# A change to a kernel

A Trainium2 kernel in raw Bass. Each change is traced through the code before it is run; then its result is given, and at the end why.

## The inputs

From the reference program:

~~~python
D_MODEL = 1024
BATCH = 1
SEQ = 1024
DEPTH = 1
DEC_BATCH = 8
DEC_SEQ = 1
PAST_LEN = 1024
PAGE_SIZE = 128
CHUNK = 128
A_GROUPS = 8
A_GROUP_DIM = 64
A_WIDTH = A_GROUPS * A_GROUP_DIM
HEAD_DIM = 64
HEADS_PER_GROUP = 4
DILATION_GROUPS = ((128, 1), (512, 4), (2048, 16))
N_DGROUPS = len(DILATION_GROUPS)
B_QK_WIDTH = N_DGROUPS * HEADS_PER_GROUP * HEAD_DIM
B_OUT_WIDTH = HEADS_PER_GROUP * HEAD_DIM
ROPE_THETA = 10000.0
IN_SPLITS = (A_WIDTH, 2 * A_WIDTH, 2 * A_WIDTH + B_QK_WIDTH, 2 * A_WIDTH + 2 * B_QK_WIDTH,
             2 * A_WIDTH + 3 * B_QK_WIDTH, 2 * A_WIDTH + 3 * B_QK_WIDTH + D_MODEL)
IN_WIDTH = 2 * A_WIDTH + 3 * B_QK_WIDTH + 2 * D_MODEL
N_EXPERT_GROUPS = 4
EXPERTS_PER_GROUP = 8
N_EXPERTS = N_EXPERT_GROUPS * EXPERTS_PER_GROUP
TOP_K = 2
D_EXPERT = 512
MOE_BLOCK = 128
EPS = 1e-6
kernel_name = 'gated_gmlp_dilated_swa_hiermoe_step'
~~~

The reference program's inputs, by name, type and shape:

~~~text
x_prompt: float32 [1, 1024, 1024]
x_sample: float32 [8, 1, 1024]
cache_kv_g0: float32 [1, 8, 128, 2, 4, 64]
cache_kv_g1: float32 [1, 8, 512, 2, 4, 64]
cache_kv_g2: float32 [1, 8, 1024, 2, 4, 64]
norm1_g: float32 [1, 1024]
w_in: float32 [1, 1024, 5376]
b_in: float32 [1, 5376]
a_ln_g: float32 [1, 512]
a_ln_b: float32 [1, 512]
w_spatial: float32 [1, 8, 128, 128]
b_spatial: float32 [1, 8, 128]
w_a_proj: float32 [1, 512, 1024]
w_b_proj: float32 [1, 256, 1024]
w_o: float32 [1, 1024, 1024]
norm2_g: float32 [1, 1024]
w_group_router: float32 [1, 1024, 4]
b_group_router: float32 [1, 4]
w_expert_router: float32 [1, 1024, 32]
b_expert_router: float32 [1, 32]
w_gate: float32 [1, 32, 1024, 512]
w_up: float32 [1, 32, 1024, 512]
w_down: float32 [1, 32, 512, 1024]
final_norm_g: float32 [1024]
~~~

## The kernel

This version passes the check below. Parts that the changes do not touch are left out, as marked.

~~~python
from contextlib import ExitStack, contextmanager
import numpy as np
import concourse.bass as bass
from concourse import mybir
from concourse.alu_op_type import AluOpType as ALU
ACT = mybir.ActivationFunctionType
F32 = mybir.dt.float32
F32R = mybir.dt.float32r
I32 = mybir.dt.int32
X = mybir.AxisListType.X
P = 128
D = 1024
KD = D // P
SEQ = 1024
NS = 8
TOK = SEQ + NS
NT = SEQ // P
TILES = NT + 1
PAST = 1024
# ... lines 20 to 30 left out
NEG = -1.0e30
NE = 32
# ... lines 33 to 40 stand in the diff
AR = HW + 2 * H
COL_U, COL_VA, COL_Q, COL_K, COL_V = 0, AW, 2 * AW, 2 * AW + NG * HW, 2 * AW + 2 * NG * HW
# ... lines 43 to 55 left out
TC = 344
# ... lines 57 to 102 left out
def build(nc, a, out):
    ctx = ExitStack()
    with ctx:
# ... lines 106 to 109 left out
        def sem_b(name):
            return ctx.enter_context(nc.semaphore(name))
# ... lines 112 to 119 left out
        h2_d = scratch("moe_input", (TOK, D))
        ys_d = scratch("expert_rows", (2 * TOK, D))
        base = (nc.sbuf_base + 63) // 64 * 64
        top = nc.sbuf_usable_end
        class Region:
            def __init__(self, at, end=top):
                self.at, self.end = at, end
            def __call__(self, name, shape, dt=F32):
                size = int(np.prod(shape[1:])) * 4
                t = nc.alloc_sbuf_tensor_at(name, shape, dt, offset=self.at)
                self.at += (size + 31) // 32 * 32
                assert self.at <= self.end, (name, self.at, self.end)
                return t
        keep = Region(base)
# ... lines 134 to 141 stand in the diff
        ss = keep("square_sums", [P, TILES])
        rstd = keep("rstd", [P, TILES])
        hh_at = keep.at
# ... lines 145 to 147 left out
        raw_at = r0.at
# ... lines 149 to 151 left out
        r1_at = r0.at
        psum = ctx.enter_context(nc.psum_tensor("psum", [P, 8, 512], F32))
        def bank(i):
            return psum[:, i, :]
        def chain_of(eng, s):
            n = [0]
            def link(ins):
                n[0] += 1
                ins.then_inc(s, 1)
                eng.wait_ge(s, n[0])
# ... lines 162 to 264 left out
        with nc.Block() as block:
# ... lines 266 to 378 left out
            def _(act):
                def h_hi(t):
                    r = rows(t)
                    act.wait_ge(s_hT, t + 1)
                    for half in range(2):
                        src = bank(3 + 2 * (t % 2) + half).rearrange("p (k q) -> p k q", k=4)[:, :, 0:r]
# ... lines 385 to 401 left out
                def split_hi(c):
                    act.wait_ge(s_w[c % 2], 16 * (c // 2 + 1))
                    if c >= 2:
                        act.wait_ge(s_pj, FIRST_STEP[c - 1])
                    nc.scalar.activation(wh[:, c % 2].rearrange("p k n -> p (k n)"),
                                         raw[:, c % 2].rearrange("p k n -> p (k n)"),
                                         ACT.Copy).then_inc(s_wh, 1)
# ... lines 409 to 462 left out
                def split_lo(c):
                    dve.wait_ge(s_wh, c + 1)
                    nc.vector.tensor_tensor(wl[:, c % 2].rearrange("p k n -> p (k n)"),
                                            raw[:, c % 2].rearrange("p k n -> p (k n)"),
                                            wh[:, c % 2].rearrange("p k n -> p (k n)").bitcast(F32),
                                            ALU.subtract).then_inc(s_wl, 1)
# ... lines 469 to 839 left out
        with nc.Block() as block:
# ... lines 841 to 935 left out
            def _(act):
# ... lines 937 to 989 left out
                for s, (u, n, j) in enumerate(GS):
# ... lines 991 to 995 left out
                    x_ = gl[u % 2][:, n, j * TC:(j + 1) * TC]
# ... lines 997 to 999 left out
            def _(dve):
# ... lines 1001 to 1017 left out
                for t in range(TILES):
                    r = rows(t)
                    cols = slice(t * P, t * P + r)
# ... lines 1021 to 1063 left out
                def combine(t):
# ... lines 1065 to 1104 left out
                    else:
                        link(red)
                        vs = new[:].rearrange("p (g w) c -> p g w c", g=NG)
                        for g in range(NG):
# ... lines 1109 to 1111 left out
                            add = nc.vector.tensor_tensor(ocm[0:NS, :], ocm[0:NS, :], vs[:, g, 2, :], ALU.add)
# ... lines 1113 to 1115 left out
                for t in range(TILES + 1):
# ... lines 1117 to 1128 left out
                    if t:
                        r = rows(t - 1)
                        cols = slice((t - 1) * P, (t - 1) * P + r)
# ... lines 1132 to 1145 left out
                for s, (u, n, j) in enumerate(GS):
# ... lines 1147 to 1151 left out
                    x_ = gl[u % 2][:, n, j * TC:(j + 1) * TC]
# ... lines 1153 to 1164 left out
            def _(pe):
# ... lines 1166 to 1222 left out
                for s, (u, n, j) in enumerate(GS):
# ... lines 1224 to 1231 left out
                    xh, xl = (sah, sal) if u % 2 == 0 else (oh_, ol_)
# ... lines 1233 to 1249 left out
        xo = r5w("x_rows", [P, 2, D])
        jk5 = r5w("square_junk2", [P, D])
        g2row = r5w("norm2_row", [P, D])
# ... lines 1253 to 1260 stand in the diff
        ramp = rc("ramps", [P, 4 + NE + 2 * NBMAX + 1 + P])
        valid = rc("valid", [P, TILES])
        num = rc("assignment_numbers", [P, 2, 2 * TILES])
        gmx = rc("group_max", [P, TILES])
        v12 = rc("top_values", [P, 2, TILES])
# ... lines 1266 to 1273 stand in the diff
        rw = Region(wraw_at, wraw_at + 2 * 2048 * 4)
        oh = rw("chosen_onehots", [P, 2, TILES, NE])
        msk = rw("chosen", [P, TILES, NE])
        msum = rw("chosen_so_far", [P, TILES, NE])
        ohp = rw("place_onehot", [P, 2, TILES, P])
        w4 = rw("group_match", [P, 4])
        pen = rw("group_penalty", [P, 4])
        em = rw("expert_logits", [P, NE])
        wmt = rw("weighted_match", [P, NE])
# ... lines 1283 to 1307 stand in the diff
        s_mth = sem_b("merged_hi_ready")
        s_mtl = sem_b("merged_lo_ready")
        s_wop = sem_b("w_o_products")
# ... lines 1311 to 1330 left out
        s_tm = sem_b("slot_table_products")
# ... lines 1332 to 1353 stand in the diff
        BY_DVE = [t for t in ORDER if t not in BY_PE]
# ... lines 1355 to 1359 left out
        s_sw = sem_b("silu_table_loaded")
# ... lines 1361 to 1363 left out
        r8 = Region(hh_at, r1_at)
        y1 = r8("first_rows", [P, TILES, D])
# ... lines 1366 to 1372 stand in the diff
        def summed(t):
# ... lines 1374 to 1387 left out
        s_gf = sem_b("final_gain_in")
# ... lines 1389 to 1411 stand in the diff
        def expert_of(eng, b):
            if isinstance(b, int) and b == 0:
                return 0
            return eng.value_load(blk[0:1, 0, bass.ds(b, 1)], min_val=0, max_val=NE - 1)
        @contextmanager
        def if_fresh(eng, b):
            if isinstance(b, int) and b == 0:
                yield
            else:
# ... lines 1421 to 1437 stand in the diff
            @block.sync
            def _(sp):
# ... lines 1440 to 1454 left out
                sp.dma_start(cbef[:], a["c_before"]).then_inc(s_fc, 16)
                sp.dma_start(cone[:], a["c_ones"]).then_inc(s_fc, 16)
                sp.dma_start(ramp[:], a["c_ramp"].partition_broadcast(P)).then_inc(s_fc, 16)
                sp.dma_start(valid[:], a["c_valid"]).then_inc(s_fc, 16)
                sp.dma_start(num[:], a["c_number"].rearrange("p c k t -> p c (k t)")).then_inc(s_fc, 16)
                for t in range(TILES):
                    r = rows(t)
# ... lines 1462 to 1495 stand in the diff
                for t in ORDER:
                    r = rows(t)
                    sp.dma_start(y1[0:r, t, :], ys_d[t * P:t * P + r]).then_inc(s_fi[t], 16)
                    sp.dma_start(y2[0:r, t, :], ys_d[TOK + t * P:TOK + t * P + r]).then_inc(s_fi[t], 16)
                for i, t in enumerate(ORDER):
                    sp.wait_ge(s_fo, i + 1)
                    sp.dma_start(y_rows[t], y2[0:rows(t), t, :]).then_inc(s_out, 16)
# ... lines 1503 to 1552 stand in the diff
                def tile_hi(t):
                    r = rows(t)
                    if t >= 2:
                        act.wait_ge(s_wop, t - 1)
                    nc.scalar.copy(mth[:, t % 2, :, 0:r], mrg[:, :, token_cols(t)]).then_inc(s_mth, 1)
# ... lines 1558 to 1575 left out
                for t in range(TILES):
# ... lines 1577 to 1581 left out
                    else:
# ... lines 1583 to 1645 stand in the diff
                for i, t in enumerate(ORDER):
# ... lines 1647 to 1659 left out
            def _(dve):
                link = chain_of(dve, s_c5)
                def tile_lo(t):
                    r = rows(t)
                    dve.wait_ge(s_mth, t + 1)
                    nc.vector.tensor_tensor(mtl[:, t % 2, :, 0:r], mrg[:, :, token_cols(t)],
                                            mth[:, t % 2, :, 0:r].bitcast(F32), ALU.subtract).then_inc(s_mtl, 1)
                def add_rows(t):
                    r = rows(t)
                    dve.wait_ge(s_wop, t + 1)
# ... lines 1670 to 1673 left out
                    for half in range(2):
                        cols = slice(512 * half, 512 * half + 512)
                        nc.vector.tensor_tensor(x2[0:r, t % 2, cols], bank(2 * (t % 2) + half)[0:r, :],
                                                xo[0:r, t % 2, cols], ALU.add).then_inc(s_x2, 1)
# ... lines 1678 to 1688 left out
                def choose(t):
# ... lines 1690 to 1713 left out
                    V.tensor_tensor(msk[0:r, t, :], oh[0:r, 0, t, :], oh[0:r, 1, t, :], ALU.add).then_inc(s_mk, 1)
                    dve.wait_ge(s_mk, 2 * t + 1)
                    if t:
                        V.tensor_tensor(msum[:, t, :], msum[:, t - 1, :], msk[:, t, :], ALU.add).then_inc(s_mk, 1)
# ... lines 1718 to 1720 left out
                def place(t):
                    r = rows(t)
                    dve.wait_ge(s_rn, t + 1)
                    V.tensor_tensor(trk[0:r], oh[0:r, :, t, :],
                                    rank_bank(t)[0:r, 0:NE].unsqueeze(1).to_broadcast([r, 2, NE]),
# ... lines 1726 to 1739 stand in the diff
                link(V.memset(msk[:, NT, :], 0.0))
# ... lines 1741 to 1745 left out
                for t in range(TILES):
                    if t + 1 < TILES:
                        tile_lo(t + 1)
                    if t == 0:
                        dve.wait_ge(s_rc, 16 * 6)
                        V.tensor_tensor(wr[:], wr[:], g2col[:].unsqueeze(2).to_broadcast([P, KD, 36]),
                                        ALU.mult).then_inc(s_wr, 1)
# ... lines 1753 to 1761 left out
                        place(t - 2)
# ... lines 1763 to 1770 stand in the diff
                dve.wait_ge(s_fe, 1)
# ... lines 1772 to 1779 left out
                V.tensor_tensor(cmpo[:], ramp[0:NE, RB:RB + NBMAX], bank(1)[0:NE, 64:65].to_broadcast([NE, NBMAX]),
# ... lines 1781 to 1811 stand in the diff
                    link(V.tensor_scalar(owner, bank(7)[0:1, 0:NBMAX], float(NE - 1), None, ALU.min))
                    link(V.memset(fresh[:, 0:1], 1.0))
# ... lines 1814 to 1819 stand in the diff
                    link(V.tensor_reduce(pg[:], ge[:], X, ALU.add))
                    link(V.reciprocal(pg[:], pg[:]))
                    dve.wait_ge(s_vx, 1)
                    link(V.tensor_scalar(wmx[:], v12[:, 1], 1.0, None, ALU.add))
                    link(V.reciprocal(wmx[:], wmx[:]))
# ... lines 1825 to 1865 stand in the diff
                        t = ORDER[i]
# ... lines 1867 to 1869 left out
                        nc.vector.scalar_tensor_tensor(y1[0:r, t, :], y1[0:r, t, :], gate2[0:r, t, 0:1],
                                                       x_row(t), ALU.mult, ALU.add).then_inc(s_f1, 1)
                        dve.wait_ge(s_f1, n + 1)
                        nc.vector.scalar_tensor_tensor(y1[0:r, t, :], y2[0:r, t, :], gate2[0:r, t, 1:2],
                                                       y1[0:r, t, :], ALU.mult, ALU.add).then_inc(s_f2, 1)
                    if i:
# ... lines 1876 to 1880 left out
                        nc.vector.scalar_tensor_tensor(y2[0:r, t, :], summed(t), rstd[0:r, t:t + 1],
                                                       gfr[0:r, :], ALU.mult, ALU.mult).then_inc(s_fo, 1)
            @block.tensor
            def _(pe):
# ... lines 1885 to 1926 left out
                for t in range(TILES):
# ... lines 1928 to 1936 left out
                    products(t, 1, range(KD)).then_inc(s_wop, 1)
# ... lines 1938 to 1963 left out
                pe.wait_ge(s_cmo, 1)
# ... lines 1965 to 2038 stand in the diff
                    pe.wait_ge(s_fx[t], 16)
# ... lines 2040 to 2042 left out
                    for half in range(2):
                        cols = slice(512 * half, 512 * half + 512)
# ... lines 2045 to 2055 left out
def _constants():
# ... lines 2057 to 2065 left out
    for g, d in enumerate((1, 4, NT)):
        order = tokens.reshape(SEQ // d, d).T.reshape(-1)
        pos = np.concatenate([order, np.full(P, PAST)]).astype(f)
# ... lines 2069 to 2095 left out
~~~

## The check

Each version is built for the chip and then run in the instruction-level simulator with its race detector on. The run must end, and the outputs must be finite and agree with the reference within bounds. A version can fail by a data race, a semaphore race, a deadlock, NaN or inf, wrong values, a read of memory that it has not written, or a refusal by the build. The simulator fills memory that was never written with NaN and refuses most reads of bytes that still belong to an earlier tile.

## Change 1, to the kernel above

~~~diff
--- before.py
+++ after.py
@@ -33,8 +33,10 @@
 NEG_GROUPS = 4
 PER_GROUP = 8
 DE = 512
-BLK = 128
+BLK = 64
 NBMAX = NE + 2 * TOK // BLK
+NR = TOK // BLK + 1
+HD = D // 2
 NONE = 1 << 12
 assert NONE > 2 * TOK
 CW = 256
@@ -134,8 +136,6 @@
         ident = keep("ident", [P, P])
         logits = keep("logits", [P, TILES, 36])
         gate2 = keep("gate2", [P, TILES, 2])
-        blk = keep("block_table", [1, 2, NBMAX], I32)
-        nblk = keep("n_blocks", [1, 2], I32)
         bcol = keep("bias_columns", [P, ZW // P])
         eps = keep("epsilon", [P, 1])
         mv = keep("va_moments", [P, TILES, 2])
@@ -1253,8 +1253,10 @@
         UN = 6
         rc_at = (top - 3328) // 64 * 64
         wraw_at = rc_at - UN * 2048 * 4
-        wraw = nc.alloc_sbuf_tensor_at("expert_raw", [P, UN, 2048], F32, offset=wraw_at)
         assert r5.at <= wraw_at
+        SET0 = (wraw_at - raw_at) // 4
+        assert UN * 2048 <= SET0
+        wraw = nc.alloc_sbuf_tensor_at("expert_raw", [P, SET0 + UN * 2048], F32, offset=raw_at)
         rc = Region(rc_at)
         cbef = rc("before", [P, P])
         cone = rc("ones", [P, P])
@@ -1266,8 +1268,10 @@
         ge = rc("group_exp", [P, TILES, 4])
         pg = rc("group_prob", [P, TILES])
         wmx = rc("value_sum", [P, TILES])
-        cmpo = rc("owner_compare", [NE, NBMAX])
-        btf = rc("block_table_float", [1, 2, NBMAX])
+        odd_ = rc("block_is_odd", [1, NBMAX // 2])
+        hcol = rc("half_offset", [P, 1])
+        pairs_ = rc("n_pairs", [1, 1])
+        assert rc.at <= top
         R4, R32, RB, R128 = 0, 4, 4 + NE, 4 + NE + NBMAX
         RP = R128 + NBMAX + 1
         NA = 2 * TILES
@@ -1283,25 +1287,30 @@
         wm1 = rw("match_max", [P, 1])
         trk = rw("rank_terms", [P, 2, NE])
         rk = rw("rank", [P, 2])
-        cm9 = rw("rank_compare", [P, 2, TILES])
+        cm9 = rw("rank_compare", [P, 2, NR])
         cnt = rw("blocks_in_expert", [P, 2, TILES])
         pos = rw("place", [P, 2])
-        cm32 = rw("total_compare", [NE, TILES])
+        cm32 = rw("total_compare", [NE, NR])
         nbc = rw("expert_blocks", [NE, 1])
         nbb = rw("expert_blocks_wide", [NE, P])
         bsum = rw("block_number", [P, 2, TILES])
         rh = Region(r1_at + 4 * 8192, r1_at + 5 * 8192)
         tfb = rh("first_block_terms", [P, TILES, NE])
         ohb = rh("block_onehot", [P, 2, TILES, NBMAX])
+        cmpo = rh("owner_compare", [NE, NBMAX])
+        btf = rh("block_table_float", [1, 3, NBMAX])
         s_fc = sem_b("routing_consts_in")
         s_ui = [sem_b(f"expert_half_in{u}") for u in range(UN)]
         SLOT = [2, 3, 4, 5, 0, 1]
+        USED = (0, 2, 1, 3, 4, 5)
+        def raw_half(base, u):
+            return wraw[:, base + 2048 * SLOT[u]:base + 2048 * SLOT[u] + 2048]
         gate_v = a["w_gate"][0].rearrange("e (u k p) n -> e u p k n", u=2, p=P)
         up_v = a["w_up"][0].rearrange("e (u k p) n -> e u p k n", u=2, p=P)
         down_v = a["w_down"][0].rearrange("e (u k p) n -> e u p k n", u=2, p=P)
-        def load_half(sp, u, e):
+        def load_half(sp, u, e, odd):
             src = (gate_v, up_v, down_v)[u // 2]
-            sp.dma_start(wraw[:, SLOT[u]].rearrange("p (k n) -> p k n", k=(2 if u >= 4 else 4)),
+            sp.dma_start(raw_half(0 if odd else SET0, u).rearrange("p (k n) -> p k n", k=(2 if u >= 4 else 4)),
                          src[bass.ds(e, 1), u % 2].rearrange("o p k n -> (o p) k n")).then_inc(s_ui[u], 16)
         s_rc = sem_b("router_consts_in")
         s_xi = [sem_b(f"x_rows_in{i}") for i in range(2)]
@@ -1332,22 +1341,21 @@
         s_cmo = sem_b("owner_compare_ready")
         s_own = sem_b("owners_counted")
         ra = Region(hh_at, raw_at)
-        weh = ra("expert_hi", [P, UN, 2048], F32R)
-        rows_at = ra.at
-        xTh = ra("block_T_hi", [P, KD, P], F32R)
-        xTl = ra("block_T_lo", [P, KD, P], F32R)
-        sil = ra("silu_gate", [P, DE])
-        hid = ra("hidden", [P, DE])
-        hTh = ra("hidden_T_hi", [P, 4, P], F32R)
-        hTl = ra("hidden_T_lo", [P, 4, P], F32R)
-        wel = Region(raw_at, r1_at)("expert_lo", [P, UN, 2048], F32R)
+        wx = ra("expert_weights", [P, UN, 2048])
+        xT = ra("block_T", [P, KD, P])
+        sil = ra("silu_gate", [BLK, DE])
+        hid = ra("hidden", [BLK, DE])
+        hT = ra("hidden_T", [P, 4, BLK])
+        yb = ra("block_out", [P, HD])
         r7 = Region(r1_at, wraw_at)
-        xg = r7("block_rows", [P, 2, D])
-        yb = r7("block_out", [P, D])
+        xg = r7("block_rows", [P, D])
         idx = r7("block_tokens", [P, 1], I32)
         odx = r7("block_out_rows", [P, 1], I32)
-        tab = r7("slot_table", [P, 2 * NBMAX], I32)
+        tab = r7("slot_table", [P, 2 * NBMAX + 4], I32)
         tbf = r7("second_choice", [P, NBMAX])
+        OUT_AT = NBMAX + 4
+        blk = r7("block_table", [1, 3, NBMAX], I32)
+        nblk = r7("n_blocks", [1, 3], I32)
         NPRE = 6
         ORDER = [NT] + list(range(NT))
         BY_PE = [1, 3, 5]
@@ -1366,7 +1374,7 @@
         y2 = r8("second_rows", [P, TILES, D])
         jk8 = r8("square_junk3", [P, D])
         dg = r8("gate_diagonals", [P, len(BY_PE), 2, P])
-        xl = Region(wraw_at + 2 * 2048 * 4)("x_rows_final_rest", [P, TILES - NPRE, D])
+        xl = Region(wraw_at + 2 * 2048 * 4, rc_at)("x_rows_final_rest", [P, TILES - NPRE, D])
         y_rows = [out[0][0, t * P:(t + 1) * P] for t in range(NT)] + [out[1].rearrange("b s d -> (b s) d")]
         def x_row(t):
             return xf[0:rows(t), t, :] if t < NPRE else xl[0:rows(t), t - NPRE, :]
@@ -1389,23 +1397,19 @@
         s_fi = [sem_b(f"expert_rows_in{t}") for t in range(TILES)]
         s_fx = [sem_b(f"x_rows_in_final{t}") for t in range(TILES)]
         s_bt = sem_b("block_table_ready")
-        s_uh = [sem_b(f"{n}_hi_ready") for n in ("gate", "up", "down")]
-        s_ul = [sem_b(f"{n}_lo_ready") for n in ("gate", "up", "down")]
-        s_um = [sem_b(f"{n}_multiplied") for n in ("gate", "up", "down")]
-        s_lh = sem_b("last_down_hi_ready")
-        s_ll = sem_b("last_down_lo_ready")
+        s_uc = [sem_b(f"expert_half_copied{u}") for u in range(UN)]
+        s_gu = sem_b("gate_up_multiplied")
+        s_dn = sem_b("down_multiplied")
         s_tb = sem_b("slot_table_ready")
         s_ix = sem_b("block_tokens_copied")
         s_ox = sem_b("block_out_rows_copied")
         s_xg = sem_b("block_rows_in")
         s_xT = sem_b("block_transposed")
-        s_xh = sem_b("block_T_hi_ready")
-        s_xl = sem_b("block_T_lo_ready")
+        s_xc = [sem_b(f"block_T_copied{i}") for i in range(2)]
         s_si = sem_b("silu_ready")
         s_hd = sem_b("hidden_ready")
         s_hT7 = sem_b("hidden_transposed")
-        s_th = sem_b("hidden_T_hi_ready")
-        s_tl = sem_b("hidden_T_lo_ready")
+        s_hc = sem_b("hidden_T_copied")
         s_xz = sem_b("block_rows_cleared")
         s_y = sem_b("block_out_ready")
         s_yo = sem_b("block_out_stored")
@@ -1421,17 +1425,32 @@
                 with eng.If(eng.value_load(blk[0:1, 1, bass.ds(b, 1)], min_val=0, max_val=1) > 0):
                     yield
         def over_blocks(eng, body):
-            body(0, 0, 0)
+            body(0, 0)
             eng.wait_ge(s_bt, 1)
             n = eng.value_load(nblk[0:1, 0:1], min_val=NE, max_val=NBMAX)
             last2 = eng.value_load(nblk[0:1, 1:2], min_val=NE - 2, max_val=NBMAX - 2)
-            body(1, 0, 1)
+            body(1, 1)
             with eng.Fori(2, NBMAX - 1, 2) as b:
                 with eng.If(b < n):
-                    body(b, b, 0)
+                    body(b, 0)
                     with eng.If(b + 1 < n):
-                        body(b + 1, b, 1)
+                        body(b + 1, 1)
             return last2
+        def raw_base(eng, b):
+            if isinstance(b, int) and b == 0:
+                return SET0
+            return eng.value_load(blk[0:1, 2, bass.ds(b, 1)], min_val=0, max_val=SET0)
+        def copy_half(eng, copy, u, b):
+            with if_fresh(eng, b):
+                e = expert_of(eng, b)
+                base = raw_base(eng, b)
+                eng.wait_ge(s_ui[u], 16 * e + 16)
+                if u < 4 and later(b, 1):
+                    eng.wait_ge(s_gu, 2 * b - 1 + u % 2)
+                if u >= 4 and later(b, 1):
+                    eng.wait_ge(s_dn, 2 * b - 1 + u % 2)
+                src = raw_half(base, u) if isinstance(base, int) else wraw[:, bass.ds(base + 2048 * SLOT[u], 2048)]
+                copy(wx[:, u], src).then_inc(s_uc[u], 1)
         def later(b, d):
             return not isinstance(b, int) or b >= d
         with nc.Block() as block:
@@ -1462,34 +1481,44 @@
                     if t + 2 < TILES:
                         load_tile(t + 2)
                     if t < 4:
-                        load_half(sp, t, 0)
+                        load_half(sp, USED[t], 0, 0)
                     sp.wait_ge(s_x2, 2 * (t + 1))
                     sp.dma_start(x2_d[t * P:t * P + r], x2[0:r, t % 2, :]).then_inc(s_x2o[t % 2], 16)
+                    if t == NT:
+                        for u in USED[:4]:
+                            sp.wait_ge(s_ui[u], 16)
+                            load_half(sp, u, 1, 1)
                     sp.wait_ge(s_h2, t + 1)
                     sp.dma_start(h2_d[t * P:t * P + r], h2[0:r, t % 2, :]).then_inc(s_h2o[t % 2], 16)
                 for i in range(2):
                     sp.wait_ge(s_x2o[i], 16 * len(range(i, TILES, 2)))
                     sp.wait_ge(s_h2o[i], 16 * len(range(i, TILES, 2)))
-                def load(e, halves):
-                    for u in halves:
-                        sp.wait_ge(s_ul[u // 2], 2 * e - 1 + u % 2)
-                        load_half(sp, u, e)
-                load(1, range(1))
-                sp.wait_ge(s_tb, 1)
+                sp.wait_ge(s_tb, 2)
                 sp.wait_ge(s_xg, 16)
-                load(1, range(1, 2))
-                for u in range(4, UN):
-                    load_half(sp, u, 0)
-                load(1, range(2, 4))
-                with sp.Fori(2, NE) as e:
-                    load(e, range(4))
-                    load(e - 1, range(4, UN))
-                load(NE - 1, range(4, UN))
+                for u in USED[4:]:
+                    load_half(sp, u, 0, 0)
+                for u in USED[4:]:
+                    sp.wait_ge(s_ui[u], 16)
+                    load_half(sp, u, 1, 1)
+                copied, landed = sp.alloc_register("awaited_copies"), sp.alloc_register("awaited_bytes")
+                def load(e, odd):
+                    sp.reg_mov(copied, e - 1)
+                    sp.reg_mov(landed, 16 * e)
+                    for u in USED:
+                        sp.wait_ge(s_uc[u], 1)
+                        sp.wait_ge(s_uc[u], copied)
+                        sp.wait_ge(s_ui[u], 32)
+                        sp.wait_ge(s_ui[u], landed)
+                        load_half(sp, u, e, odd)
+                with sp.Fori(2, NE - 1, 2) as e:
+                    load(e, 0)
+                    load(e + 1, 1)
                 sp.wait_ge(s_bt, 1)
                 sp.dma_start(gfr[:], a["final_norm_g"].partition_broadcast(P)).then_inc(s_gf, 16)
                 for t in range(TILES):
                     if t == NPRE:
-                        sp.wait_ge(s_ul[0], 2 * NE)
+                        for u in range(2):
+                            sp.wait_ge(s_uc[u], NE - 1)
                     sp.dma_start(x_row(t), x2_d[t * P:t * P + rows(t)]).then_inc(s_fx[t], 16)
                 last2 = sp.value_load(nblk[0:1, 1:2], min_val=NE - 2, max_val=NBMAX - 2)
                 sp.wait_ge(s_yo, 16 * last2 + 32)
@@ -1503,50 +1532,51 @@
                 sp.wait_ge(s_out, 16 * TILES)
             @block.gpsimd
             def _(pool):
-                for buf in (1, 0):
-                    pool.wait_ge(s_wop, TILES - buf)
-                    pool.memset(xg[:, buf], 0.0).then_inc(s_xz, 1)
-                pool.wait_ge(s_xz, 2)
+                pool.wait_ge(s_wop, TILES)
+                pool.memset(xg[:], 0.0).then_inc(s_xz, 1)
+                pool.wait_ge(s_xz, 1)
                 for i in range(2):
                     pool.wait_ge(s_h2o[i], 16 * len(range(i, TILES, 2)))
-                pool.wait_ge(s_tb, 1)
+                pool.wait_ge(s_tb, 2)
                 count = pool.alloc_register("awaited_count")
-                def gather(b, buf):
-                    if later(b, 2):
-                        pool.wait_ge(s_xT, b - 1)
-                    if later(b, 1):
-                        pool.wait_ge(s_xg, 16 * b)
-                    if later(b, 2):
-                        nc.gpsimd.tensor_copy(idx[:], tab[:, bass.ds(b, 1)]).then_inc(s_ix, 1)
-                        pool.reg_mov(count, b - 1)
-                        pool.wait_ge(s_ix, 1)
-                        pool.wait_ge(s_ix, count)
-                    pool.indirect_dma_start(xg[:, buf], None, h2_d[:, :],
-                                            bass.IndirectOffsetOnAxis(ap=idx[:] if later(b, 2) else tab[:, b:b + 1],
-                                                                      axis=0),
+                ys_halves = ys_d[:, :].rearrange("r (h c) -> (r h) c", h=2)
+                def fetch(ap):
+                    pool.indirect_dma_start(xg[:], None, h2_d[:, :], bass.IndirectOffsetOnAxis(ap=ap, axis=0),
                                             bounds_check=TOK - 1, oob_is_err=False).then_inc(s_xg, 16)
+                def gather(b):
+                    pool.reg_mov(count, b + 3)
+                    pool.wait_ge(s_xT, 4)
+                    pool.wait_ge(s_xT, count)
+                    for two in range(2):
+                        half = slice(BLK * two, BLK * two + BLK)
+                        nc.gpsimd.tensor_copy(idx[half], tab[half, bass.ds(b + 3, 1)]).then_inc(s_ix, 1)
+                    pool.reg_mov(count, b + 1)
+                    pool.wait_ge(s_ix, 2)
+                    pool.wait_ge(s_ix, count)
+                    fetch(idx[:])
                 def scatter(b):
                     if later(b, 1):
                         pool.wait_ge(s_yo, 16 * b)
-                    nc.gpsimd.tensor_copy(odx[:], tab[:, bass.ds(b + NBMAX, 1)]).then_inc(s_ox, 1)
+                    nc.gpsimd.tensor_copy(odx[:], tab[:, bass.ds(b + OUT_AT, 1)]).then_inc(s_ox, 1)
                     pool.reg_mov(count, b + 1)
                     pool.wait_ge(s_ox, 1)
                     pool.wait_ge(s_ox, count)
-                    pool.reg_mov(count, 2 * b + 2)
-                    pool.wait_ge(s_ox, 1)
                     pool.wait_ge(s_y, count)
-                    pool.indirect_dma_start(ys_d[:, :], bass.IndirectOffsetOnAxis(ap=odx[:], axis=0),
-                                            yb[:], None, bounds_check=2 * TOK - 1,
+                    pool.indirect_dma_start(ys_halves, bass.IndirectOffsetOnAxis(ap=odx[:], axis=0),
+                                            yb[:], None, bounds_check=4 * TOK - 1,
                                             oob_is_err=False).then_inc(s_yo, 16)
-                def body(b, even, odd):
-                    gather(b + 1, 1 - odd)
-                    if later(b, 2):
-                        scatter(b - 2)
-                gather(0, 0)
+                def body(b, odd):
+                    if odd:
+                        gather(b)
+                    if later(b, 1):
+                        scatter(b - 1)
+                fetch(tab[:, 0:1])
+                pool.wait_ge(s_xT, 2)
+                fetch(tab[:, 2:3])
                 last2 = over_blocks(pool, body)
-                scatter(last2)
                 scatter(last2 + 1)
-                pool.wait_ge(s_xg, 16 * last2 + 48)
+                pairs = pool.value_load(nblk[0:1, 2:3], min_val=NE // 2, max_val=NBMAX // 2)
+                pool.wait_ge(s_xg, 16 * pairs + 32)
                 pool.wait_ge(s_yo, 16 * last2 + 32)
             @block.scalar
             def _(act):
@@ -1583,63 +1613,41 @@
                         copy_T(t)
                         root(t)
                 act.wait_ge(s_wop, TILES)
-                def split_hi(m, b):
-                    with if_fresh(act, b):
-                        e = expert_of(act, b)
-                        for u in (2 * m, 2 * m + 1):
-                            act.wait_ge(s_ui[u], 16 * e + 16)
-                            if later(b, 1):
-                                act.wait_ge(s_um[m], 2 * b - 1 + u % 2)
-                            nc.scalar.copy(weh[:, u], wraw[:, SLOT[u]]).then_inc(s_uh[m], 1)
-                split_hi(0, 0)
-                split_hi(1, 0)
+                copy_half(act, nc.scalar.copy, 0, 0)
+                copy_half(act, nc.scalar.copy, 1, 0)
                 act.wait_ge(s_ge, 1)
                 nc.scalar.activation(ge[:], ge[:], ACT.Exp).then_inc(s_gx, 1)
                 act.wait_ge(s_vd, 1)
                 nc.scalar.activation(v12[:, 1], v12[:, 1], ACT.Exp).then_inc(s_vx, 1)
                 act.wait_ge(s_vx, 1)
-                nc.scalar.activation(sil[:, 0:1], v12[:, 1, 0:1], ACT.Silu).then_inc(s_sw, 1)
+                nc.scalar.activation(sil[:, 0:1], v12[0:BLK, 1, 0:1], ACT.Silu).then_inc(s_sw, 1)
                 act.wait_ge(s_sw, 1)
                 def silu(b):
-                    act.wait_ge(s_um[0], 2 * b + 2)
+                    act.wait_ge(s_gu, 2 * b + 2)
                     if later(b, 1):
                         act.wait_ge(s_hd, b)
-                    nc.scalar.activation(sil[:], bank(0), ACT.Silu).then_inc(s_si, 1)
-                def rows_hi(b):
+                    nc.scalar.activation(sil[:], psum[BLK:P, 0, :], ACT.Silu).then_inc(s_si, 1)
+                def rows_copied(b):
                     act.wait_ge(s_xT, b + 1)
-                    for half in range(2):
-                        nc.scalar.copy(xTh[:, 4 * half:4 * half + 4].rearrange("p k q -> p (k q)"),
-                                       bank(2 + half)).then_inc(s_xh, 1)
-                def hidden_hi(b):
+                    nc.scalar.copy(xT[:, 0:4].rearrange("p k q -> p (k q)"), bank(2)).then_inc(s_xc[0], 2)
+                def hidden_copied(b):
                     act.wait_ge(s_hT7, b + 1)
-                    nc.scalar.copy(hTh[:].rearrange("p k q -> p (k q)"), bank(4)).then_inc(s_th, 1)
-                def out_rows(b):
-                    act.wait_ge(s_um[2], 2 * b + 2)
+                    nc.scalar.copy(hT[:].rearrange("p k q -> p (k q)"), bank(4)[:, 0:4 * BLK]).then_inc(s_hc, 1)
+                def body(b, odd):
                     if later(b, 1):
-                        act.wait_ge(s_yo, 16 * b)
-                    for half in range(2):
-                        nc.scalar.copy(yb[:, 512 * half:512 * half + 512], bank(5 + half)).then_inc(s_y, 1)
-                def body(b, even, odd):
+                        copy_half(act, nc.scalar.copy, 0, b)
+                        silu(b - 1)
+                    if not odd:
+                        rows_copied(b)
                     if later(b, 1):
-                        split_hi(0, b)
-                        silu(b - 1)
-                    rows_hi(b)
-                    if later(b, 1):
-                        split_hi(1, b)
-                    if later(b, 2):
-                        out_rows(b - 2)
-                    if later(b, 1):
-                        hidden_hi(b - 1)
-                        split_hi(2, b - 1)
+                        copy_half(act, nc.scalar.copy, 1, b)
+                        hidden_copied(b - 1)
+                        copy_half(act, nc.scalar.copy, 4, b - 1)
                 last2 = over_blocks(act, body)
                 silu(last2 + 1)
-                for u in range(2):
-                    act.wait_ge(s_ui[4 + u], 16 * NE)
-                    nc.scalar.copy(weh[:, u], wraw[:, SLOT[4 + u]]).then_inc(s_lh, 1)
-                act.wait_ge(s_hT7, last2 + 2)
-                nc.scalar.copy(xTh[:, 0:4].rearrange("p k q -> p (k q)"), bank(4)).then_inc(s_th, 1)
-                out_rows(last2)
-                out_rows(last2 + 1)
+                hidden_copied(last2 + 1)
+                copy_half(act, nc.scalar.copy, 4, last2 + 1)
+                act.wait_ge(s_uc[5], NE)
                 for n, t in enumerate(BY_PE):
                     for c in range(2):
                         nc.scalar.mul(dg[:, n, c, :], ident[:], gate2[:, t, c:c + 1]).then_inc(s_dg, 1)
@@ -1726,14 +1734,16 @@
                                     ALU.mult).then_inc(s_rr, 1)
                     dve.wait_ge(s_rr, t + 1)
                     link(V.tensor_reduce(rk[0:r, :], trk[0:r], X, ALU.add))
-                    link(V.tensor_tensor(cm9[0:r], rk[0:r, :].unsqueeze(2).to_broadcast([r, 2, TILES]),
-                                         ramp[0:r, R128:R128 + TILES].unsqueeze(1).to_broadcast([r, 2, TILES]),
+                    link(V.tensor_tensor(cm9[0:r], rk[0:r, :].unsqueeze(2).to_broadcast([r, 2, NR]),
+                                         ramp[0:r, R128:R128 + NR].unsqueeze(1).to_broadcast([r, 2, NR]),
                                          ALU.is_ge))
                     link(V.tensor_reduce(cnt[0:r, :, t], cm9[0:r], X, ALU.add))
                     link(V.scalar_tensor_tensor(pos[0:r, :], cnt[0:r, :, t], -float(BLK), rk[0:r, :],
                                                 ALU.mult, ALU.add))
                     for c in range(2):
-                        link(V.tensor_scalar(ohp[0:r, c, t, :], ramp[0:r, RP:RP + P], pos[0:r, c:c + 1],
+                        link(V.tensor_scalar(ohp[0:r, c, t, :].rearrange("p (two q) -> p two q", two=2),
+                                             ramp[0:r, RP + P - BLK:RP + P].unsqueeze(1).to_broadcast([r, 2, BLK]),
+                                             pos[0:r, c:c + 1],
                                              num[0:r, 1, c * TILES + t:c * TILES + t + 1],
                                              ALU.is_equal, ALU.mult))
                 link(V.memset(oh[:, :, NT, :], 0.0))
@@ -1763,8 +1773,8 @@
                 place(NT - 1)
                 choose(NT)
                 dve.wait_ge(s_tot, 1)
-                link(V.tensor_tensor(cm32[:], ramp[0:NE, R128:R128 + TILES],
-                                     bank(0)[0:NE, 0:1].to_broadcast([NE, TILES]), ALU.is_lt))
+                link(V.tensor_tensor(cm32[:], ramp[0:NE, R128:R128 + NR],
+                                     bank(0)[0:NE, 0:1].to_broadcast([NE, NR]), ALU.is_lt))
                 link(V.tensor_reduce(nbc[:], cm32[:], X, ALU.add))
                 V.tensor_scalar(nbb[:], nbc[:].to_broadcast([NE, P]), 1.0, None, ALU.max).then_inc(s_nb, 1)
                 place(NT)
@@ -1781,31 +1791,18 @@
                                 ALU.is_ge).then_inc(s_cmo, 1)
                 normed(NT)
                 link = chain_of(dve, s_c6)
-                def split_lo(m, b):
-                    with if_fresh(dve, b):
-                        e = expert_of(dve, b)
-                        for u in (2 * m, 2 * m + 1):
-                            dve.wait_ge(s_uh[m], 2 * e + 1 + u % 2)
-                            nc.vector.tensor_tensor(wel[:, u], wraw[:, SLOT[u]], weh[:, u].bitcast(F32),
-                                                    ALU.subtract).then_inc(s_ul[m], 1)
                 def hidden(b):
                     dve.wait_ge(s_si, b + 1)
-                    dve.wait_ge(s_um[1], 2 * b + 2)
                     if later(b, 1):
                         dve.wait_ge(s_hT7, b)
-                    nc.vector.tensor_tensor(hid[:], bank(1), sil[:], ALU.mult).then_inc(s_hd, 1)
-                def rows_lo(b):
-                    for half in range(2):
-                        dve.wait_ge(s_xh, 2 * b + half + 1)
-                        nc.vector.tensor_tensor(
-                            xTl[:, 4 * half:4 * half + 4].rearrange("p k q -> p (k q)"), bank(2 + half),
-                            xTh[:, 4 * half:4 * half + 4].rearrange("p k q -> p (k q)").bitcast(F32),
-                            ALU.subtract).then_inc(s_xl, 1)
-                def hidden_lo(b):
-                    dve.wait_ge(s_th, b + 1)
-                    nc.vector.tensor_tensor(hTl[:].rearrange("p k q -> p (k q)"), bank(4),
-                                            hTh[:].rearrange("p k q -> p (k q)").bitcast(F32),
-                                            ALU.subtract).then_inc(s_tl, 1)
+                    nc.vector.tensor_tensor(hid[:], psum[0:BLK, 0, :], sil[:], ALU.mult).then_inc(s_hd, 1)
+                def rows_copied(b):
+                    dve.wait_ge(s_xT, b + 2)
+                    nc.vector.tensor_copy(xT[:, 4:8].rearrange("p k q -> p (k q)"), bank(3)).then_inc(s_xc[1], 2)
+                def out_rows(b):
+                    dve.wait_ge(s_dn, 2 * b + 2)
+                    dve.wait_ge(s_ox, b + 1)
+                    nc.vector.tensor_copy(yb[:], bank(5)).then_inc(s_y, 1)
                 def block_table():
                     owner, fresh = btf[:, 0, :], btf[:, 1, :]
                     dve.wait_ge(s_own, 1)
@@ -1814,6 +1811,14 @@
                     link(V.tensor_tensor(fresh[:, 1:], owner[:, 1:], owner[:, 0:NBMAX - 1], ALU.not_equal))
                     link(V.tensor_copy(nblk[:, 0:1], bank(7)[0:1, 64:65]))
                     link(V.tensor_scalar(nblk[:, 1:2], bank(7)[0:1, 64:65], -2.0, None, ALU.add))
+                    odds = ramp[0:1, RB:RB + NBMAX].rearrange("p (b two) -> p two b", two=2)[:, 1]
+                    link(V.tensor_tensor(odd_[:], odds, bank(7)[0:1, 64:65].to_broadcast([1, NBMAX // 2]), ALU.is_lt))
+                    link(V.tensor_reduce(pairs_[:], odd_[:], X, ALU.add))
+                    link(V.tensor_copy(nblk[:, 2:3], pairs_[:]))
+                    set_ = btf[:, 2, :]
+                    link(V.tensor_copy(blk[:, 2, :], owner))
+                    link(V.tensor_scalar(blk[:, 2, :], blk[:, 2, :], 1, None, ALU.bitwise_and))
+                    link(V.tensor_scalar(set_, blk[:, 2, :], -float(SET0), float(SET0), ALU.mult, ALU.add))
                     V.tensor_copy(blk[:], btf[:]).then_inc(s_bt, 1)
                 def gates():
                     dve.wait_ge(s_gx, 1)
@@ -1825,41 +1830,42 @@
                     link(V.tensor_tensor(gate2[:, :, 0], pg[:], wmx[:], ALU.mult))
                     link(V.tensor_tensor(gate2[:, :, 1], gate2[:, :, 0], v12[:, 1], ALU.mult))
                 dve.wait_ge(s_h2, TILES)
-                split_lo(0, 0)
+                copy_half(dve, nc.vector.tensor_copy, 2, 0)
                 dve.wait_ge(s_tm, 1)
                 prod = bank(4)[:, 0:NBMAX]
                 link(V.tensor_scalar(tbf[:], prod, float(TOK - NONE), -float(TOK), ALU.is_ge, ALU.mult))
-                V.scalar_tensor_tensor(tab[:, 0:NBMAX], prod, float(NONE), tbf[:], ALU.add, ALU.add).then_inc(s_tb, 1)
-                link(V.tensor_scalar(tab[:, NBMAX:2 * NBMAX], prod, float(NONE), None, ALU.add))
+                link(V.tensor_scalar(tab[:, NBMAX:OUT_AT], prod[:, 0:4], 0.0, float(NONE), ALU.mult, ALU.add))
+                for two in range(2):
+                    half = slice(BLK * two, BLK * two + BLK)
+                    V.scalar_tensor_tensor(
+                        tab[half, 0:NBMAX].rearrange("p (s e) -> p e s", e=2)[:, 0],
+                        prod[half].rearrange("p (s e) -> p e s", e=2)[:, two], float(NONE),
+                        tbf[half].rearrange("p (s e) -> p e s", e=2)[:, two], ALU.add, ALU.add).then_inc(s_tb, 1)
+                link(V.tensor_scalar(hcol[:], cbef[:, BLK:BLK + 1], -1.0, float(2 * NONE + 1), ALU.mult, ALU.add))
+                link(V.tensor_scalar(tab[:, OUT_AT:OUT_AT + NBMAX], prod, 2.0, hcol[:], ALU.mult, ALU.add))
                 V.tensor_tensor(ge[:], logits[:, :, 0:4], gmx[:].unsqueeze(2).to_broadcast([P, TILES, 4]),
                                 ALU.subtract).then_inc(s_ge, 1)
                 V.tensor_tensor(v12[:, 1], v12[:, 1], v12[:, 0], ALU.subtract).then_inc(s_vd, 1)
-                def body(b, even, odd):
+                copy_half(dve, nc.vector.tensor_copy, 3, 0)
+                def body(b, odd):
                     if later(b, 1):
-                        split_lo(0, b)
+                        copy_half(dve, nc.vector.tensor_copy, 2, b)
                         hidden(b - 1)
-                    else:
-                        split_lo(1, 0)
-                    rows_lo(b)
+                    if not odd:
+                        rows_copied(b)
                     if later(b, 1):
-                        split_lo(1, b)
-                        hidden_lo(b - 1)
-                        split_lo(2, b - 1)
+                        copy_half(dve, nc.vector.tensor_copy, 3, b)
+                        if later(b, 2):
+                            out_rows(b - 2)
+                        copy_half(dve, nc.vector.tensor_copy, 5, b - 1)
                     else:
                         block_table()
                         gates()
                 last2 = over_blocks(dve, body)
-                def last_lo(u):
-                    dve.wait_ge(s_lh, u + 1)
-                    nc.vector.tensor_tensor(wel[:, u], wraw[:, SLOT[4 + u]], weh[:, u].bitcast(F32),
-                                            ALU.subtract).then_inc(s_ll, 1)
-                last_lo(0)
                 hidden(last2 + 1)
-                last_lo(1)
-                dve.wait_ge(s_th, last2 + 2)
-                nc.vector.tensor_tensor(xTl[:, 0:4].rearrange("p k q -> p (k q)"), bank(4),
-                                        xTh[:, 0:4].rearrange("p k q -> p (k q)").bitcast(F32),
-                                        ALU.subtract).then_inc(s_tl, 1)
+                out_rows(last2)
+                copy_half(dve, nc.vector.tensor_copy, 5, last2 + 1)
+                out_rows(last2 + 1)
                 dve.wait_ge(s_gf, 16)
                 for i in range(TILES + 1):
                     if i < TILES and ORDER[i] not in BY_PE:
@@ -1965,74 +1971,59 @@
                 nc.tensor.matmul(bank(7)[0:1, 0:NBMAX], cone[0:NE, 0:1], cmpo[:], start=True, stop=True) \
                     .then_inc(s_own, 1)
                 keep_busy(18)
-                def rows_T(b, buf):
-                    pe.wait_ge(s_xg, 16 * b + 16)
-                    if later(b, 1):
-                        pe.wait_ge(s_xl, 2 * b)
+                def rows_T(b):
+                    pe.wait_ge(s_xg, 8 * b + 16)
                     for k in range(KD):
                         m = nc.tensor.transpose(bank(2 + k // 4)[:, (k % 4) * P:(k % 4 + 1) * P],
-                                                xg[:, buf, k * P:(k + 1) * P], ident[:])
-                    m.then_inc(s_xT, 1)
-                def gate_up(m_, b):
+                                                xg[:, k * P:(k + 1) * P], ident[:])
+                        if k % 4 == 3:
+                            m.then_inc(s_xT, 1)
+                def gate_up(b, odd):
                     e = expert_of(pe, b)
-                    if later(b, 1):
-                        pe.wait_ge((s_si, s_hd)[m_], b)
                     for u in range(2):
-                        pe.wait_ge(s_ul[m_], 2 * e + 1 + u)
-                        if m_ == 0:
-                            pe.wait_ge(s_xl, 2 * b + 1 + u)
+                        if not odd:
+                            pe.wait_ge(s_xc[u], b + 2)
+                        for m_ in (1, 0):
+                            pe.wait_ge(s_uc[2 * m_ + u], e + 1)
                         for k in range(4):
-                            cols = slice(512 * k, 512 * k + 512)
-                            h_, l_ = weh[:, 2 * m_ + u, cols], wel[:, 2 * m_ + u, cols]
-                            xh, xl = xTh[:, 4 * u + k], xTl[:, 4 * u + k]
-                            for i, (x_, w_) in enumerate(((xh, h_), (xh, l_), (xl, h_))):
-                                m = nc.tensor.matmul(bank(m_), x_, w_, start=(u == 0 and k == 0 and i == 0),
-                                                     stop=(u == 1 and k == 3 and i == 2))
-                        m.then_inc(s_um[m_], 1)
+                            x_ = xT[:, 4 * u + k, BLK * odd:BLK * odd + BLK]
+                            for m_, at in ((1, 0), (0, BLK)):
+                                m = nc.tensor.matmul(psum[at:at + BLK, 0, :], x_,
+                                                     wx[:, 2 * m_ + u, 512 * k:512 * k + 512],
+                                                     start=(u == 0 and k == 0), stop=(u == 1 and k == 3))
+                        m.then_inc(s_gu, 1)
                 def hidden_T(b):
                     pe.wait_ge(s_hd, b + 1)
                     if later(b, 1):
-                        pe.wait_ge(s_tl, b)
+                        pe.wait_ge(s_hc, b)
+                        pe.wait_ge(s_hc, 1)
                     for k in range(4):
-                        m = nc.tensor.transpose(bank(4)[:, k * P:(k + 1) * P], hid[:, k * P:(k + 1) * P], ident[:])
+                        m = nc.tensor.transpose(bank(4)[:, k * BLK:(k + 1) * BLK], hid[:, k * P:(k + 1) * P],
+                                                ident[0:BLK, 0:BLK])
                     m.then_inc(s_hT7, 1)
-                def down(b, halves=range(2), last=False):
-                    if not last:
-                        e = expert_of(pe, b)
-                    if 0 in halves:
-                        pe.wait_ge(s_tl, b + 1)
-                        if later(b, 1):
-                            pe.wait_ge(s_y, 2 * b)
-                    for u in halves:
-                        if last:
-                            pe.wait_ge(s_ll, u + 1)
-                        else:
-                            pe.wait_ge(s_ul[2], 2 * e + 1 + u)
-                        at = u if last else 4 + u
+                def down(b):
+                    e = expert_of(pe, b)
+                    pe.wait_ge(s_hc, b + 1)
+                    if later(b, 1):
+                        pe.wait_ge(s_y, b)
+                    for u in range(2):
+                        pe.wait_ge(s_uc[4 + u], e + 1)
                         for k in range(2):
-                            for half in range(2):
+                            for half, at in ((0, 0), (1, BLK)):
                                 cols = slice(1024 * k + 512 * half, 1024 * k + 512 * half + 512)
-                                h_, l_ = weh[:, at, cols], wel[:, at, cols]
-                                xTa, xTb = (xTh, xTl) if last else (hTh, hTl)
-                                xh, xl = xTa[:, 2 * u + k], xTb[:, 2 * u + k]
-                                for i, (x_, w_) in enumerate(((xh, h_), (xh, l_), (xl, h_))):
-                                    m = nc.tensor.matmul(bank(5 + half), x_, w_,
-                                                         start=(u == 0 and k == 0 and i == 0),
-                                                         stop=(u == 1 and k == 1 and i == 2))
-                        m.then_inc(s_um[2], 1)
-                def body(b, even, odd):
-                    rows_T(b, odd)
-                    if later(b, 2):
-                        down(b - 2)
+                                m = nc.tensor.matmul(psum[at:at + BLK, 5, :], hT[:, 2 * u + k], wx[:, 4 + u, cols],
+                                                     start=(u == 0 and k == 0), stop=(u == 1 and k == 1))
+                        m.then_inc(s_dn, 1)
+                def body(b, odd):
+                    gate_up(b, odd)
+                    if odd:
+                        rows_T(b + 1)
                     if later(b, 1):
-                        hidden_T(b - 1)
-                    gate_up(0, b)
-                    gate_up(1, b)
+                        down(b - 1)
+                    hidden_T(b)
+                rows_T(0)
                 last2 = over_blocks(pe, body)
-                down(last2, [0])
-                hidden_T(last2 + 1)
-                down(last2, [1])
-                down(last2 + 1, last=True)
+                down(last2 + 1)
                 pe.wait_ge(s_dg, 2 * len(BY_PE))
                 keep_busy(45)
                 for n, t in enumerate(BY_PE):
~~~

### Trace

1. Diff in order.
 - BLK becomes 64; NR and HD are new.
 - `blk` and `nblk` move from `keep` to `r7` and grow to 3 rows.
 - `wraw` spans `raw_at` up to `rc_at`: set 1 at base 0, set 0 at SET0.
 - `cmpo` and `btf` move to `rh`; `odd_`, `hcol`, `pairs_` join `rc`.
 - The hi/lo split buffers become `wx`, `xT`, `hT`; `yb` is [P, 512].
 - `tab` has 2*NBMAX+4 columns.
 - Semaphores `s_uc`, `s_gu`, `s_dn`, `s_xc`, `s_hc` replace the split ones.
 - SP, Pool, ACT, DVE and PE block loops are rewritten; banks 0, 2, 3, 4, 5.

2. Constants. TOK is 1032, so NBMAX = 32 + 2064//64 = 64 and NR = 17. An expert may hold 1032 rows, ceil(1032/64) = 17, so 17 thresholds suffice. `is_lt` over R128 yields the ceiling only if the thresholds begin at 0. Then `cnt` is floor(rank/64)+1 and `pos` lies in -64..-1. Does `ramp[..., RP + P - BLK:RP + P]` match? It does if RP holds -128..-1, as the old formula with 128 needs; the last 64 are -64..-1. The body of `_constants` is left out. Ramp width is 4+32+128+1+128 = 293, and the slice ends at 165+128 = 293.

3. Space in `rc` (3328 bytes): 512+512+1184+64+160+64+96+160+64+64+128+32+32 = 3072. It fits. `rh` holds 1152+4608+256+768 = 6784 of 8192. `rw` holds 15488 of 16384. `ra` holds 49152+4096+2048+2048+1024+2048 = 60416, below the 65536 that the old contents filled. The old `wel` of 49152 bytes fitted between `raw_at` and `r1_at`, so `UN * 2048 <= SET0` holds. `r7` shrinks.

4. Tables. `ohp` repeats the 64 one-hots, so partitions p and p+64 of `prod` carry the same slot. `tab[half, 2s]` receives `prod[half, 2s+two]`: lower half block 2s, upper half block 2s+1. Are unwritten odd columns read? The gathers use columns 0, 2 and b+3 with b odd, up to 66; columns 64..67 hold NONE. All are written. Output index: `hcol` is 2*NONE where `cbef[p,64]` is 1, which a strict "before" matrix gives for p<64, else 2*NONE+1. That is row half 0 below and half 1 above, matching `psum[at:at + BLK, 5, :]`. Empty slots give 8192 or 8193, above 4127; on the gather side 3064, above 1031.

5. Gather counts. `rows_T` adds 2 to `s_xT`. Pool fetches pair 0, waits 2, fetches pair 1. `gather(1)` waits 4, i.e. rows_T(2), then fetches pair 2; `gather(3)` waits 6. PE rows_T(2) waits 8*2+16 = 32, two fetches; rows_T(n) waits 8n+16, n/2+1 fetches. One fetch is in flight at a time, so `idx` and `xg` are never overwritten in use. The end has 2+floor(n/2) fetches; `pairs` counts odd b<n, and the wait is 16*pairs+32. Equal for odd and even n.

6. Weights. ACT copies halves 0, 1, 4; DVE 2, 3, 5. For u=0 at block b the wait is `s_gu` 2b-1, the u=0 increment of block b-1; for u=1, 2b. `s_dn` works alike. Every expert has at least one block, so `s_uc[u]` reaches e+1 as expert e is copied, which PE awaits. SP load(e) waits `s_uc` e-1: expert e-2, the previous owner of that set, is copied. For e=2 that is 1, for e=31 it is 30. Base: `SET0 - SET0*(owner & 1)`, even to SET0, agreeing with `load_half(sp, u, e, odd)`.

7. Early load of expert 1 at t == NT, after `s_x2` 18. It writes `raw_at`+16384 to +49152. Does a phase tensor still live there? `s_x2` 18 implies the last `w_o` products are done, so `mrg` and the projection weights are free. The placement of `r5w` is left out; its three tensors visible as `x_rows`, `square_junk2`, `norm2_row` total 16384 bytes. Slots 0 and 1 are loaded only after `s_tb` and `s_xg`. The printed lines show no overlap.

8. PSUM. gate_up writes bank 0, up at partitions 0-63 and gate at 64-127, each with its own start. The Trainium skill's PSUM page measures first-matmul clearing per bank and 32-partition quadrant, so the two groups do not clear each other. gate_up(b) follows hidden_T(b-1), which waited `s_hd` b, so both readers of bank 0 are done. Banks 2 and 3 are rewritten by rows_T(b+1) after gate_up waited `s_xc`. Bank 4 is rewritten after `s_hc` b; the first hidden_T waits on `hidden(0)`, after DVE's reads of `prod`. Bank 5 waits `s_y` b.

9. SBUF reuse. `hT` is rewritten after hidden_T(b), behind down(b-1) on PE; matmuls complete in program order by the TensorE page. `xT` is rewritten after rows_T, behind the odd gate_up. `yb` is rewritten after `s_ox` b+1, which Pool raises only past `s_yo` 16*b.

10. Deadlock, blocks 0 to 2. PE body 0 stalls at hidden_T(0) on `s_hd` 1. ACT and DVE finish body 0, `s_bt` fires, and in body 1 they copy half 0 and half 2 (expert 1 at most, already loaded), then silu(0) and hidden(0). PE goes on to gate_up(1), rows_T(2), down(0). Pool body 1 does gather(1), then waits `s_y` 1 in scatter(0), having raised `s_ox` 1 first; DVE out_rows(0) in body 2 follows. SP load(2) needs half 4 of expert 0, copied by ACT in body 1. No cycle. At the tail, DVE runs hidden(n-1), out_rows(n-2), copy 5, out_rows(n-1), and PE down(n-1) waits `s_y` n-1. It ends.

11. End phase. `xl` lies in set 0 slots 2 and 3; SP waits `s_uc` 0 and 1 at 31, expert 30, the last even one. `dg` falls in set 1's low slots; ACT waits `s_uc[5]` at NE. `y1` and `y2` wait for all `s_yo`.

12. Operands. `silu` reads PSUM from partition 64 and writes SBUF from 0, one input, so no quadrant rule on two SBUF inputs applies. `then_inc(s_xc[0], 2)` is a compute increment of 2, while the skill's overview says compute semaphores step by 1; whether the builder objects is not shown. The `bitwise_and` on int32 `blk` uses an integer immediate on raw bits.

13. Weighing. Counts, reuse and space all close in the printed lines. The riskiest new access is the early load of expert 1 into the old raw area, closed by `sp.wait_ge(s_x2, 2 * (t + 1))` as far as printed. Remaining doubt lies in that placement and in the increment of 2. A pass is forecast.

Verdict before the run: it passes the check (chance of passing: 71 in 100).

### Result

The version failed with a data race.

~~~text
RaceCondition: Serialization hazard (Pool instruction with Q7 core 4 reading SBUF partitions 64-79 then Pool instruction with Q7 core 0 reading SBUF partitions 64-79): the earlier instruction completes at semaphore $192 >= 32 and engine Pool has only waited for $192 >= 16 when the current instruction issues; two Q7 cores both reading, or both writing, the same 16 SBUF partitions at the same time can corrupt data and hang the Pool engine (seen on trn2 hardware). Make the Pool engine wait for the earlier instruction's completion before it issues the current one.
Earlier instruction:
I-9223 :  PL DMACopy out=[dt.float32@expert_rows_set:[[512, 4128], [1, 512]]] in=[dt.float32@block_out_8881_set:[[512, 128], [1, 512]], dt.int32@block_out_rows_8884_set:[[1, 128], [1, 1]], R[Pool_val_4127_9221]] queue=qPoolDynamic mode=Copy oob_is_err=False cce_op=AluOpType.bypass single_packet=False ant_dge_precooked=False  update:S[block_out_stored]+=16
Current instruction:
I-9238 :  PL TensorCopy out=[dt.int32@block_tokens_8883_set+64:[[1, 64], [1, 1]]] in=[dt.int32@slot_table_8885_set:R[Pool_tmp_9243][[132, 64], [1, 1]]]  update:S[block_tokens_copied]++1
~~~

## Trying a fix

The message pairs two Pool instructions. The earlier one is the store of `yb` through `odx`: `scatter(1)` in body 2, which waits `s_yo` 16 before issue and completes at 32. The current one is the `two = 1` copy of `gather(3)`. Pool counts Q7 cores from the operand's start partition, so `idx[half]` and `tab[half, ...]` starting at 64 put core 0 on partitions 64-79, which core 4 reads for the store. The change's split, `half = slice(BLK * two, BLK * two + BLK)`, set this off. Matching core assignments or a wait on the store would repair it. Both halves copy column `b + 3`, so one copy from partition 0 needs no extra wait. It must raise `s_ix` by 2 to keep the counts. The printed `odx` copy already starts at 0.

~~~diff
--- before.py
+++ after.py
@@ -1548,7 +1548,5 @@
                     pool.wait_ge(s_xT, 4)
                     pool.wait_ge(s_xT, count)
-                    for two in range(2):
-                        half = slice(BLK * two, BLK * two + BLK)
-                        nc.gpsimd.tensor_copy(idx[half], tab[half, bass.ds(b + 3, 1)]).then_inc(s_ix, 1)
+                    nc.gpsimd.tensor_copy(idx[:], tab[:, bass.ds(b + 3, 1)]).then_inc(s_ix, 2)
                     pool.reg_mov(count, b + 1)
                     pool.wait_ge(s_ix, 2)
~~~

One copy over all 128 partitions gives core k partitions 16k to 16k+15, as the store does, so no two cores share a group. `s_ix` reaches 2 at b = 1 and 4 at b = 3, still `b + 1`. The increment of 2 has a precedent in `s_xc`, though not on Pool. No space changes. The odd-block loop and the final phase lie beyond the first stop and may hide another fault; a pass is more likely than not. Chance of passing: 77 in 100.

The patched version passed the check.

The patched version passed, which bears out the cause in the simulator; it was not run on a chip. The patch cures the fault: the store may still be in flight, but each core again meets its own partitions, so no wait was added. It gives up only the split of the copy, which served no purpose since both halves read column `b + 3`. The increment of 2 on `s_ix` held too, and the printed code shows no other Pool copy to mend.

## Why change 1 failed

The Trainium skill's GPSIMD page adds that consecutive Pool instructions are no barrier between the cores.

None of the waits in `gather` supplies that order: the one on `s_xT` says nothing about the store, and the one on `s_ix` concerns only the copies. Before change 1 no such wait was needed, because `idx[:]` was copied whole from partition 0.

A chip would be exposed: the message reports that such pairs can corrupt data and hang the Pool engine, as seen on trn2.

The trace in hindsight. Step 5 fell short. Its sentence "One fetch is in flight at a time, so `idx` and `xg` are never overwritten in use" looks at fetches and overwriting only. The scatter DMA, also a Pool instruction, was never set beside the following `gather`, and read against read on different cores was not asked about.

Step 12 checked the partition-64 operand of `silu` but not the Pool operands `idx[half]` and `tab[half, ...]`, so it silently assumed that the start partition does not matter on Pool. The printed lines showed the exposure: the halves begin at 0 and `BLK`, and `scatter(b)` awaits only `16 * b`, a number that step 9 itself quoted for `yb`, which leaves the newest scatter open.

Step 13 weighed wrongly: it named the early load of expert 1 as the riskiest new access and left doubt only there and in the increment of 2, while the access that failed was the split copy in `gather`.

The increment of 2 doubted in step 12 drew no objection: the patched version keeps `then_inc(s_xc[0], 2)`, adds another on `s_ix`, and passes. The recounted space sums of step 3 stand.

To carry over. When the operands of two Pool instructions start at different partitions, recount the Q7 cores of each from its own start.
